# A change to a kernel

A Trainium2 kernel in Tile for eight cores. Each change is traced through the code before it is run; then its result is given, and at the end why.

## The inputs

From the reference program:

~~~python
D_MODEL = 1024
BATCH = 1
SEQ = 1024
DEPTH = 1
CHUNK = 64
Q_BLOCK = 128
HEAD_DIM = D_MODEL // 16
N_HEADS_DIFF = D_MODEL // 256
N_HEADS_SB = D_MODEL // 128
DIFF_QK_WIDTH = N_HEADS_DIFF * 2 * HEAD_DIM
DIFF_V_WIDTH = N_HEADS_DIFF * 2 * HEAD_DIM
SB_WIDTH = N_HEADS_SB * HEAD_DIM
N_BRANCHES = 2
IN_WIDTH = 2 * DIFF_QK_WIDTH + DIFF_V_WIDTH + 3 * SB_WIDTH + N_BRANCHES * D_MODEL
D_FF = ((8 * D_MODEL // 3 + 255) // 256) * 256
CONV_WIDTH = 3
N_BUCKETS = 32
MAX_DISTANCE = 128
NORM_EPS = 1e-6
kernel_name = "hybrid_diff_stickbreak_convffn_block"
_drawn_inputs = setup_float32
def setup_float32(seed: int = 0) -> dict:
    key = jax.random.key(0)
    ks = jax.random.split(key, 20)
    f32 = jnp.float32
    nrm = lambda k, shape, s: jax.random.normal(k, shape, f32) * s
    return {
        "x": nrm(ks[0], (BATCH, SEQ, D_MODEL), 1.0),
        "norm_mix_g": 1.0 + nrm(ks[1], (DEPTH, D_MODEL), 0.02),
        "w_in": nrm(ks[2], (DEPTH, D_MODEL, IN_WIDTH), D_MODEL ** -0.5),
        "diff_lambda_q1": nrm(ks[3], (DEPTH, HEAD_DIM), 0.1),
        "diff_lambda_k1": nrm(ks[4], (DEPTH, HEAD_DIM), 0.1),
        "diff_lambda_q2": nrm(ks[5], (DEPTH, HEAD_DIM), 0.1),
        "diff_lambda_k2": nrm(ks[6], (DEPTH, HEAD_DIM), 0.1),
        "diff_subln_g": 1.0 + nrm(ks[7], (DEPTH, 2 * HEAD_DIM), 0.02),
        "rel_bias": nrm(ks[8], (N_BUCKETS, N_HEADS_DIFF), 0.5),
        "w_branch_diff": nrm(ks[9], (DEPTH, DIFF_V_WIDTH, D_MODEL), DIFF_V_WIDTH ** -0.5),
        "w_branch_sb": nrm(ks[10], (DEPTH, SB_WIDTH, D_MODEL), SB_WIDTH ** -0.5),
        "w_out": nrm(ks[11], (DEPTH, D_MODEL, D_MODEL), D_MODEL ** -0.5),
        "norm_ffn_g": 1.0 + nrm(ks[12], (DEPTH, D_MODEL), 0.02),
        "w_ffn_up": nrm(ks[13], (DEPTH, D_MODEL, 2 * D_FF), D_MODEL ** -0.5),
        "ffn_conv_w": nrm(ks[14], (DEPTH, CONV_WIDTH, D_FF), CONV_WIDTH ** -0.5),
        "ffn_conv_b": nrm(ks[15], (DEPTH, D_FF), 0.02),
        "w_ffn_down": nrm(ks[16], (DEPTH, D_FF, D_MODEL), D_FF ** -0.5),
        "norm_final_g": 1.0 + nrm(ks[17], (D_MODEL,), 0.02),
    }
def setup_float32(seed=0):
    import zlib
    import numpy as np
    out = dict(_drawn_inputs(seed))
    spreads = {}
    factors = {'norm_mix_g': 2.876,
     'diff_lambda_q1': 4.769,
     'diff_lambda_k1': 3.463,
     'diff_lambda_q2': 8.0,
     'diff_subln_g': 6.245,
     'norm_ffn_g': 4.03,
     'ffn_conv_b': 5.586,
     'norm_final_g': 2.871}
    for name, (base, spread) in spreads.items():
        noise = np.random.default_rng([zlib.crc32(name.encode()), seed]).standard_normal(out[name].shape)
        drawn = base * np.exp(spread * noise) if base else spread * noise
        out[name] = __import__('jax').numpy.asarray(drawn.astype(out[name].dtype))
    for name, factor in factors.items():
        out[name] = (out[name] * factor).astype(out[name].dtype)
    return out
def setup_inputs():
    return {k: jnp.asarray(v).astype(jnp.bfloat16) for k, v in setup_float32(0).items()}
~~~

## The kernel

This version passes the check below. Parts that the changes do not touch are left out, as marked.

~~~python
import contextlib
import math
import numpy as np
import concourse.bass as bass
from concourse import mybir
from concourse.replica_groups import get_cc_xor_peer_info
BF = mybir.dt.bfloat16
F32 = mybir.dt.float32
ACT = mybir.ActivationFunctionType
ALU = mybir.AluOpType
AX = mybir.AxisListType
ET = mybir.EngineType
D = 1024
S = 1024
FF = 2816
FH = FF // 2
NT = FH // 128
EPS = 1e-6
NEG = -30000.0
GROUP = [list(range(8))]
# ... lines 21 to 29 left out
def carve(region, off, shape, dt=BF):
    n = (2 if dt == F32 else 1) * int(np.prod(shape))
    v = region[:, off : off + n]
    if dt == F32:
        v = v.bitcast(F32)
    if len(shape) > 1:
        names = "abc"[: len(shape)]
        v = v.rearrange("p (%s) -> p %s" % (" ".join(names), " ".join(names)), **{k: d for k, d in zip(names, shape)})
    return v
def kernel(tc, ins, outs):
    nc = tc.nc
    pid = nc.partition_id()
    par = pid % 2
    out = outs[0][0]
    x = ins["x"][0]
    w_in = ins["w_in"][0]
    wup = ins["w_ffn_up"][0]
    wdown = ins["w_ffn_down"][0]
# ... lines 48 to 51 left out
    onehot_d = nc.inline_tensor(onehot, name="onehot_tab")
    with contextlib.ExitStack() as es:
        const = es.enter_context(tc.sbuf_pool(name="const", bufs=1))
        wts = es.enter_context(tc.sbuf_pool(name="wts", bufs=1))
        act = es.enter_context(tc.sbuf_pool(name="act", bufs=1))
        work = es.enter_context(tc.sbuf_pool(name="work", bufs=2))
        small = es.enter_context(tc.sbuf_pool(name="small", bufs=4))
        dram = es.enter_context(tc.tile_pool(name="dram", bufs=1, space=bass.MemoryType.DRAM))
        psum1 = contextlib.ExitStack()
        ps1 = psum1.enter_context(tc.psum_pool(name="ps1", bufs=1))
        def psA(shape=(128, 512), dt=F32):
            return ps1.tile(list(shape), dt, name="psA", tag="A", bufs=4)
        def psS(shape=(128, 1024), dt=F32):
            return ps1.tile(list(shape), dt, name="psS", tag="S", bufs=2)
        RA = act.tile([128, 8192], BF, name="RA")
        RB = act.tile([128, 8192], BF, name="RB")
        wgm = wts.tile([128, 16384], BF, name="wgm")
        wbx = wts.tile([128, 16384], BF, name="wbx")
        wq = wts.tile([128, 8, 128], BF, name="wq")
        wk = wts.tile([128, 8, 128], BF, name="wk")
        wv = wts.tile([128, 8, 192], BF, name="wv")
        wa = wts.tile([128, 8, FH], BF, name="wa")
        wb = wts.tile([128, 8, FH], BF, name="wb")
        wg = carve(wgm, 0, [8, 2048])
        wbd = carve(wbx, 0, [4, D])
        wbs = carve(wbx, 4096, [4, D])
        wo = carve(wbx, 8192, [8, D])
        wdn = carve(wbx, 0, [NT, D])
        xs = [carve(RA, j * D, [D]) for j in range(8)]
        hT = carve(RB, 0, [8, S])
        qT = act.tile([128, S], BF, name="qT")
        kd = act.tile([128, S], BF, name="kd")
        ks = act.tile([128, S], BF, name="ks")
        V = act.tile([128, 8, 192], BF, name="V")
        dV = act.tile([128, 8, 64], BF, name="dV")
        sp0 = act.tile([128, 2048], BF, name="sp0")
        tg = act.tile([128, 2048], BF, name="tg")
        asum = [carve(tg, 0, [4, 512]), carve(RA, 0, [8, 512])]
        sp = [carve(sp0, 0, [4, 512]), carve(RB, 2048, [8, 512])]
        E = [carve(RB, 6144, [4, 512]), carve(RA, 4096, [8, 512])]
        snd = act.tile([128, 8, 192], BF, name="snd")
        rcv = act.tile([128, 8, 192], BF, name="rcv")
        hown = act.tile([128, 8, 128], BF, name="hown")
        h2own = act.tile([128, 8, 132], BF, name="h2own")
        h2par = act.tile([128, 8, 132], BF, name="h2par")
        lst = act.tile([128, 8, 2], BF, name="lst")
        hx = act.tile([128, 8, 3, 2], BF, name="hx")
        hrem = act.tile([128, 8, 2], BF, name="hrem")
        dpsx = act.tile([128, 2, 512], BF, name="dpsx")
        dpsy = act.tile([128, 2, 512], BF, name="dpsy")
        dprx = [act.tile([128, 512], BF, name=f"dprx{h}") for h in range(2)]
        dpry = [act.tile([128, 512], BF, name=f"dpry{h}") for h in range(2)]
# ... lines 104 to 117 stand in the diff
        brsrc = bass.AP(tensor=bdr[:].tensor, offset=bdr[:].offset, ap=[[1, 128], [1, 256]])
# ... lines 119 to 127 stand in the diff
            (wk[:, :, 0:64], wcols(pid * 64 + 512, 64)),
            (wk[:, :, 64:128], wcols(pid * 64 + 2048, 64)),
            (xs[4], x[512:640, :]),
            (xs[5], x[640:768, :]),
            (xs[6], x[768:896, :]),
            (xs[7], x[896:1024, :]),
        ]:
            nc.sync.dma_start(dst, src)
        ones = const.tile([128, 128], BF, name="ones")
        nc.vector.memset(ones[:], 1.0)
        ident = const.tile([128, 128], BF, name="ident")
        jrev = const.tile([128, 128], BF, name="jrev")
        tri = const.tile([128, 128], BF, name="tri")
        shf = const.tile([128, 128], BF, name="shf")
        shl = const.tile([128, 128], BF, name="shl")
        for dst, op, base, step in (
            (ident, ALU.is_equal, 0, -1),
            (jrev, ALU.is_equal, -127, 1),
            (tri, ALU.is_ge, 0, -1),
            (shf, ALU.is_equal, 1, -1),
            (shl, ALU.is_equal, -127, -1),
        ):
            nc.gpsimd.affine_select(
                out=dst[:], in_=ones[:], compare_op=op, fill=0.0, base=base, pattern=[[step, 128]], channel_multiplier=1
            )
        nc.vector.tensor_tensor(shf[:], shf[:], ident[:], ALU.subtract)
        mhalf = const.tile([128, 4], F32, name="mhalf")
# ... lines 155 to 263 stand in the diff
            nc.tensor.matmul(pd[:], shf[:], V[:, j0 : j0 + 4, 128:192], start=True, stop=False)
            if j0 == 0:
                nc.tensor.matmul(pd[:, 1:4, :], shl[:], V[:, 0:3, 128:192], start=False, stop=True)
            else:
                nc.tensor.matmul(pd[:], shl[:], V[:, j0 - 1 : j0 + 3, 128:192], start=False, stop=True)
            nc.vector.tensor_copy(dV[:, j0 : j0 + 4, :], pd[:])
        def sb_z(h, i):
            nb = 4 * (h + 1)
            q0 = max(i * 128 - 512 * h, 0)
            pz = psA()
            nc.tensor.matmul(
                pz[:, q0:512], ks[:, i * 128 : (i + 1) * 128], qT[:, 512 * h + q0 : 512 * (h + 1)], start=True, stop=True
            )
            nc.scalar.activation(sp[h][:, i, q0:512], pz[:, q0:512], ACT.Softplus)
            if i >= 4 * h:
                blk = sp[h][:, i, q0 : q0 + 128]
                nc.gpsimd.affine_select(
                    out=blk, in_=blk, compare_op=ALU.is_gt, fill=0.0, base=0, pattern=[[1, 128]], channel_multiplier=-1
                )
            if i < nb - 1:
                a0 = max((i + 1) * 128 - 512 * h, 0)
                a1 = max((i + 2) * 128 - 512 * h, 0)
                if a1 > a0:
                    nc.vector.tensor_copy(asum[h][:, i, a0:a1], sp[h][:, i + 1, a0:a1])
                if a1 < 512:
                    nc.vector.tensor_tensor(
                        asum[h][:, i, a1:512], asum[h][:, i + 1, a1:512], sp[h][:, i + 1, a1:512], ALU.add
                    )
        def sb_e(h, i):
            nb = 4 * (h + 1)
            q0 = max(i * 128 - 512 * h, 0)
            a0 = max((i + 1) * 128 - 512 * h, 0)
            pc = psA()
            nc.tensor.matmul(pc[:, q0:512], tri[:], sp[h][:, i, q0:512], start=True, stop=i == nb - 1)
            if i < nb - 1:
                nc.tensor.matmul(pc[:, a0:512], ones[:], asum[h][:, i, a0:512], start=False, stop=True)
            nc.scalar.activation(E[h][:, i, q0:512], pc[:, q0:512], ACT.Exp, scale=-1.0)
            if i >= 4 * h:
                blk = E[h][:, i, q0 : q0 + 128]
                nc.gpsimd.affine_select(
                    out=blk, in_=blk, compare_op=ALU.is_ge, fill=0.0, base=0, pattern=[[1, 128]], channel_multiplier=-1
                )
# ... lines 306 to 313 stand in the diff
            s = psS()
            b0 = max(n - 256, 0)
            for c0 in range(0, n, 512):
                c1 = min(n, c0 + 512)
                nc.tensor.matmul(
                    s[:, c0:c1], qT[:, j * 128 : (j + 1) * 128], kd[:, c0:c1], start=True, stop=False, skip_group_check=True
                )
                lo, hi = max(c0, b0), c1
                if lo < hi:
                    off = 256 - (n - lo)
                    nc.tensor.matmul(
                        s[:, lo:hi], jrev[:], brev[:, off : off + hi - lo], start=False, stop=True, skip_group_check=True
# ... lines 326 to 373 stand in the diff
        nc.vector.tensor_copy(cols[:], vt[:, 0:64])
# ... lines 375 to 425 stand in the diff
            tc.collective(
                replica_groups=GROUP,
                alternate_barrier_sems=True,
                shared_outs=[h2par[:], hrem[:], *(b[:] for b in dprx + dpry), gat],
                sems=9,
# ... lines 431 to 469 stand in the diff
        ox = [psB(), psB()]
# ... lines 471 to 476 stand in the diff
                fs = slice((4 * c + i) * 128, (4 * c + i + 1) * 128)
                nc.tensor.matmul(pm[:, i, :], m1[:, 0, fs], ident[:], start=True, stop=False)
                nc.tensor.matmul(pm[:, i, :], m1[:, 1, fs], ident[:], start=False, stop=True)
            nc.scalar.copy(mT[:, 4 * c : 4 * c + 4, :], pm[:])
        for k0 in (0, 4):
            for c in range(2):
                for k in range(k0, k0 + 4):
                    nc.tensor.matmul(
# ... lines 485 to 512 stand in the diff
            p = get_cc_xor_peer_info(arm.logical, 1)
            cc.remote_dma(
                h2par[:], h2own[:], remote_sem=sa, pid=p.peer_pid, routing_id=p.peer_routing_id, dma_engine_mask=p.peer_dma_mask
            )
            if c % 2 == 1 and c < 7:
                for d in (c + 1, c + 2):
                    p = get_cc_xor_peer_info(arm.logical, c ^ d)
                    m = p.peer_dma_mask
                    cc.remote_dma(
                        hrem[:], lst[:], remote_sem=sh, pid=p.peer_pid, routing_id=p.peer_routing_id, dma_engine_mask=m & -m
                    )
            cc.wait_inc(sa, 16, acquire=[h2par[:]])
            if c >= 2:
                cc.wait_inc(sh, 1, acquire=[hrem[:]])
        gfin = carve(RA, 7168, [D])
        nc.sync.dma_start(gfin, ins["norm_final_g"].rearrange("(o d) -> o d", o=1).broadcast_to([128, D]))
# ... lines 529 to 534 stand in the diff
        nc.vector.tensor_copy(h2par[:, :, 0:2], hx[:, :, bass.ds(par, 1), :].rearrange("p k o c -> p k (o c)"))
        nc.vector.tensor_copy(h2par[:, :, 130:132], hx[:, :, bass.ds(par + 1, 1), :].rearrange("p k o c -> p k (o c)"))
        for c in range(2):
            cs = slice(c * 512, (c + 1) * 512)
            nc.vector.scalar_tensor_tensor(x1[:, cs], ox[c][:], 0.5, xo[:, cs], ALU.mult, ALU.add)
        gl = carve(wgm, 8192, [NT, 2, 128], BF)
        ups = {}
        def up_own(t):
            fs = slice(t * 128, (t + 1) * 128)
            pa, pb = psB((128, 2, 130)), psB((128, 2, 130))
            ups[t] = (pa, pb)
            for ps, w in ((pa, wa), (pb, wb)):
                v = ps[:].rearrange("p a b -> p (a b)")
                for k in range(8):
                    nc.tensor.matmul(v[:, 132:260], w[:, k, fs], h2own[:, k, 2:130], start=k == 0, stop=k == 7)
        def up_par(t):
            fs = slice(t * 128, (t + 1) * 128)
            pa, pb = ups[t]
            for ps, w in ((pa, wa), (pb, wb)):
# ... lines 554 to 556 left out
            c1 = carve(RB, 512 * (t % 2), [2, 128], F32)
            nc.scalar.activation(c1, pa[:, :, 2:130], ACT.Identity, bias=cbcol(t), scale=cwcol(2, t))
            c2 = carve(RB, 1024 + 512 * (t % 2), [2, 128], F32)
            nc.vector.scalar_tensor_tensor(c2, pa[:, :, 1:129], cwcol(1, t), c1, ALU.mult, ALU.add)
            c3 = carve(RB, 2048 + 512 * (t % 2), [2, 128], F32)
            nc.vector.scalar_tensor_tensor(c3, pa[:, :, 0:128], cwcol(0, t), c2, ALU.mult, ALU.add)
            g1 = carve(RB, 3072 + 256 * (t % 2), [2, 128], BF)
            nc.scalar.activation(g1, c3, ACT.Gelu)
            nc.vector.tensor_tensor(gl[:, t, :, :], g1, pb[:, :, 2:130], ALU.mult)
# ... lines 566 to 569 left out
        for t in range(3, NT):
            up_own(t)
            up_par(t)
        dx = [psB(), psB()]
        dy = [psB(), psB()]
        def down(dst, part, c, slot):
            for t in range(NT):
                nc.tensor.matmul(
                    dst[c][:],
                    gl[:, t, bass.ds(slot, 1), :].rearrange("p o f -> p (o f)"),
                    wdn[:, t, c * 512 : (c + 1) * 512],
                    start=t == 0,
                    stop=t == NT - 1,
                )
            nc.scalar.copy(part[:, c, :], dst[c][:])
        def finalize(dd, got, y, f):
            sy = small.tile([128, 2], F32, name="sy")
            for c in range(2):
                cs = slice(c * 512, (c + 1) * 512)
                nc.vector.tensor_tensor(y[:, cs], dd[c][:], x1[:, cs], ALU.add)
                nc.vector.tensor_tensor(y[:, cs], y[:, cs], got[c][:], ALU.add)
                nc.scalar.activation(junk[:, cs], y[:, cs], ACT.Square, accum_out=sy[:, c : c + 1])
            s2 = small.tile([128, 2], F32, name="s2")
            nc.vector.tensor_scalar(s2[:, 0:1], sy[:, 0:1], 1.0 / D, EPS, ALU.mult, ALU.add)
            nc.vector.scalar_tensor_tensor(s2[:, 1:2], sy[:, 1:2], 1.0 / D, s2[:, 0:1], ALU.mult, ALU.add)
            r2 = rstd_from(s2[:, 1:2])
            for c in range(2):
                cs = slice(c * 512, (c + 1) * 512)
                nc.vector.scalar_tensor_tensor(f[:, cs], y[:, cs], r2[:], gfin[:, cs], ALU.mult, ALU.mult)
        def to_rank0(cc, arm, c, dst, src, sem):
            p = get_cc_xor_peer_info(arm.logical, c)
            cc.remote_dma(dst, src, remote_sem=sem, pid=p.peer_pid, routing_id=p.peer_routing_id, dma_engine_mask=p.peer_dma_mask)
        def rank0_total(arm, ranks):
            return sum(get_cc_xor_peer_info(arm.logical + r, r).peer_dma_mask.bit_count() for r in ranks)
        for c in range(2):
            down(dx, dpsx, c, par)
        for arm in tc.SwitchCoreId([ET.Pool], n=128):
            c = arm.logical % 8
            p = get_cc_xor_peer_info(arm.logical, 1)
            for h in range(2):
                if c % 2 == 0:
                    cc.remote_dma(
                        dprx[h][:], dpsx[:, h, :], remote_sem=(sd0, sd1)[h], pid=p.peer_pid, routing_id=p.peer_routing_id, dma_engine_mask=p.peer_dma_mask
                    )
                else:
                    cc.wait_inc((sd0, sd1)[h], 16, acquire=[dprx[h][:]])
        yx = carve(RB, 5120, [D], F32)
# ... lines 617 to 624 left out
        for arm in tc.SwitchCoreId([ET.Pool], n=128):
            c = arm.logical % 8
            p = get_cc_xor_peer_info(arm.logical, 1)
            for h in range(2):
                if c % 2 == 1:
                    cc.remote_dma(
                        dpry[h][:], dpsy[:, h, :], remote_sem=(se0, se1)[h], pid=p.peer_pid, routing_id=p.peer_routing_id, dma_engine_mask=p.peer_dma_mask
                    )
                else:
                    cc.wait_inc((se0, se1)[h], 16, acquire=[dpry[h][:]])
            if c == 0:
                cc.wait_inc(sgx, rank0_total(arm, (1, 3, 5, 7)), acquire=[gat])
# ... lines 637 to 649 left out
        for h in range(2):
            hs = slice(h * 512, (h + 1) * 512)
            for arm in tc.SwitchCoreId([ET.Pool], n=128):
                if arm.logical % 8 == 0:
                    cc.wait_inc((sgy, sgz)[h], rank0_total(arm, (2, 4, 6)), acquire=[gat[:, 2:8, hs]])
            nc.sync.dma_start(orows[0, :, 1:4, hs], grows[:, 0, 1:4, hs])
        coll.close()
~~~

## The check

Each version is built for the chip and then run in the instruction-level simulator with its race detector on. The run must end, and the outputs must be finite and agree with the reference within bounds. A version can fail by a data race, a semaphore race, a deadlock, NaN or inf, wrong values, a read of memory that it has not written, or a refusal by the build. The simulator fills memory that was never written with NaN and refuses most reads of bytes that still belong to an earlier tile. Tile gives a tile its slot at its first write; tiles of one tag take their slots in the order in which the code first writes them, while other ready work may be reordered; a deadlock over slots is found when the kernel is built. The race detector takes semaphore waits and drains, with what follows from them, as order. Queue order serves between TensorE's matmuls and transposes, except in the row-tile case below; on another engine it does not order a compute instruction's write after an earlier compute instruction's read, whatever the distance. It also counts as data races, when nothing orders them, two engines on one PSUM bank and 32-partition quadrant, reads included; two matmuls from different row tiles of one tiling mode into one bank and quadrant; and two Pool instructions in which different Q7 cores both read or both write the same 16 partitions, the cores being counted from each operand's start partition. A wait on an engine's compute instruction covers its earlier compute instructions. Most reads of SBUF or PSUM bytes last written under another tensor's name are refused, padding included.

## Change 1, to the kernel above

~~~diff
--- before.py
+++ after.py
@@ -104,14 +104,17 @@
         x1 = carve(RA, 4096, [D], F32)
         junk = act.tile([128, D], BF, name="junk")
         rb = carve(snd[:].rearrange("p a b -> p (a b)"), 0, [512], F32)
+        manual = contextlib.ExitStack()
+        manual.enter_context(tc.manual_schedule(engines={ET.PE, ET.Activation, ET.DVE, ET.Pool, ET.SP}))
         def wcols(off, n):
             return w_in[:, bass.ds(off, n)].rearrange("(k p) c -> p k c", p=128)
         gmr = const.tile([8, 128], BF, name="gmr")
         nc.gpsimd.dma_start(gmr[:], ins["norm_mix_g"][0].rearrange("(t f) -> t f", f=128))
         relb = const.tile([32, 1], BF, name="relb")
         nc.gpsimd.dma_start(relb[:], ins["rel_bias"][:, :])
-        oh = const.tile([32, 384], F32, name="oh")
-        nc.gpsimd.dma_start(oh[:], onehot_d[:, :])
+        ohf = carve(tg, 0, [384], F32)[0:32, :]
+        nc.gpsimd.dma_start(ohf, onehot_d[:, :])
+        oh = const.tile([32, 384], BF, name="oh")
         bdr = dram.tile([1, 384], BF, name="bdr")
         bvec = const.tile([1, 384], BF, name="bvec")
         brev = const.tile([128, 256], BF, name="brev")
@@ -119,9 +122,9 @@
         for dst, src in [
             (xs[0], x[0:128, :]),
             (xs[1], x[128:256, :]),
+            (xs[2], x[256:384, :]),
             (wv[:, :, 0:128], wcols((pid // 2) * 128 + 1024, 128)),
             (wv[:, :, 128:192], wcols(pid * 64 + 2560, 64)),
-            (xs[2], x[256:384, :]),
             (xs[3], x[384:512, :]),
             (wq[:, :, 0:64], wcols(pid * 64, 64)),
             (wq[:, :, 64:128], wcols(pid * 64 + 1536, 64)),
@@ -155,109 +158,71 @@
         nc.vector.memset(mhalf[:], -0.5)
         nc.vector.memset(kd[64:128, :], 0.0)
         nc.vector.memset(ks[0:64, :], 0.0)
-        nc.vector.memset(hrem[:], 0.0)
-        for b in dprx + dpry:
-            nc.vector.memset(b[:], 0.0)
-        nc.vector.memset(h2own[:], 0.0)
+        vecs = const.tile([128, 128], BF, name="vecs")
+        nc.gpsimd.memset(vecs[:], 0.0)
         warm = psA((128, 128))
-        for _ in range(20):
+        for _ in range(24):
             nc.tensor.matmul(warm[:], ones[:], ones[:], start=True, stop=True)
         gt = psA((128, 8), BF)
         nc.tensor.transpose(gt[:], gmr[:], ident[0:8, 0:8])
         gmc = const.tile([128, 8], F32, name="gmc")
         nc.vector.tensor_copy(gmc[:], gt[:])
-        relf = const.tile([32, 1], F32, name="relf")
-        nc.vector.tensor_copy(relf[:], relb[:])
-        bps = psA((1, 384))
-        nc.tensor.matmul(bps[:], relf[:], oh[:], start=True, stop=True)
-        nc.scalar.copy(bvec[:], bps[:])
-        nc.sync.dma_start(bdr[:], bvec[:])
-        nc.sync.dma_start(brev[:], brsrc)
         def rstd_from(t, width=1):
             r = small.tile([128, width], F32, name="rs_b")
             nc.gpsimd.tensor_tensor(r[:], t, mhalf[:, 0:width], ALU.pow)
             return r
-        for c in range(8):
-            nc.sync.dma_start(
-                wg[:, :, c * 256 : (c + 1) * 256],
-                w_in[:, 3072 + c * 256 : 3072 + (c + 1) * 256].rearrange("(k p) c -> p k c", p=128),
-            )
-        vecs = const.tile([128, 128], BF, name="vecs")
-        nc.gpsimd.memset(vecs[:], 0.0)
-        cw = ins["ffn_conv_w"][0]
-        for j in range(3):
-            nc.sync.dma_start(
-                vecs[j * NT : (j + 1) * NT, :],
-                cw[j, bass.ds(par * FH, FH)].rearrange("(t f) -> t f", f=128),
-            )
-        nc.sync.dma_start(
-            vecs[33:44, :], ins["ffn_conv_b"][0, bass.ds(par * FH, FH)].rearrange("(t f) -> t f", f=128)
-        )
-        nc.sync.dma_start(vecs[52:60, :], ins["norm_ffn_g"][0].rearrange("(t f) -> t f", f=128))
-        nc.sync.dma_start(vecs[60:61, :], ins["diff_subln_g"][:, :])
-        lamv = const.tile([128, 4, 64], BF, name="lamv")
-        for n, nm in enumerate(("diff_lambda_q1", "diff_lambda_k1", "diff_lambda_q2", "diff_lambda_k2")):
-            nc.sync.dma_start(lamv[:, n, :], ins[nm][0:1, :].broadcast_to([128, 64]))
-        for w, nm in ((wbs, "w_branch_sb"), (wbd, "w_branch_diff")):
-            for k in range(0, 4, 2):
-                nc.sync.dma_start(
-                    w[:, k : k + 2, :], ins[nm][0, k * 128 : (k + 2) * 128, :].rearrange("(k p) c -> p k c", p=128)
-                )
-        for k in range(0, 8, 2):
-            nc.sync.dma_start(
-                wo[:, k : k + 2, :], ins["w_out"][0, k * 128 : (k + 2) * 128, :].rearrange("(k p) c -> p k c", p=128)
-            )
-        def load_up(t0, t1):
-            n = (t1 - t0) * 128
-            for w, base in ((wa, 0), (wb, FF)):
-                nc.sync.dma_start(
-                    w[:, :, t0 * 128 : t1 * 128],
-                    wup[:, bass.ds(par * FH + (base + t0 * 128), n)].rearrange("(k p) c -> p k c", p=128),
-                )
-        load_up(0, 2)
-        load_up(2, 4)
         rs = const.tile([128, 8], F32, name="rs")
-        dhi = [None] * 8
-        dlo = [None] * 8
-        def x_tile(j):
-            pt = psS((128, 8, 128), BF)
+        pts = {}
+        pvs = {}
+        dhl = [None] * 8
+        def x_in(j):
+            pts[j] = psS((128, 8, 128), BF)
             for k in range(8):
-                nc.tensor.transpose(pt[:, k, :], xs[j][:, k * 128 : (k + 1) * 128], ident[:])
-            nc.vector.tensor_tensor(
-                hT[:, :, j * 128 : (j + 1) * 128], pt[:], gmc[:].unsqueeze(2).broadcast_to([128, 8, 128]), ALU.mult
-            )
+                nc.tensor.transpose(pts[j][:, k, :], xs[j][:, k * 128 : (k + 1) * 128], ident[:])
             ssq = small.tile([128, 1], F32, name="ssq")
             nc.scalar.activation(junk[:], xs[j][:], ACT.Square, accum_out=ssq[:])
+            nc.vector.tensor_tensor(
+                hT[:, :, j * 128 : (j + 1) * 128],
+                pts.pop(j)[:],
+                gmc[:].unsqueeze(2).broadcast_to([128, 8, 128]),
+                ALU.mult,
+            )
             t = small.tile([128, 1], F32, name="rs_a")
             nc.gpsimd.tensor_scalar(t[:], ssq[:], 1.0 / D, EPS, ALU.mult, ALU.add)
             nc.gpsimd.tensor_tensor(rs[:, j : j + 1], t[:], mhalf[:, 0:1], ALU.pow)
+        def diag(j):
             hi = work.tile([128, 128], BF, name="dhi", bufs=4)
+            lo = work.tile([128, 128], BF, name="dlo", bufs=4)
             nc.vector.tensor_scalar(hi[:], ident[:], rs[:, j : j + 1], None, ALU.mult)
-            lo = work.tile([128, 128], BF, name="dlo", bufs=4)
             nc.vector.scalar_tensor_tensor(lo[:], ident[:], rs[:, j : j + 1], hi[:], ALU.mult, ALU.subtract)
-            dhi[j], dlo[j] = hi, lo
-        def v_tile(j):
-            pv = psA((128, 192))
+            dhl[j] = (hi, lo)
+        def v_mm(j):
+            pvs[j] = psA((128, 192))
             for k in range(8):
-                nc.tensor.matmul(pv[:], hT[:, k, j * 128 : (j + 1) * 128], wv[:, k, :], start=k == 0, stop=k == 7)
-            nc.scalar.activation(V[:, j, :], pv[:], ACT.Identity, scale=rs[:, j : j + 1])
-        def qk_half(h):
-            c0 = h * 512
+                nc.tensor.matmul(pvs[j][:], hT[:, k, j * 128 : (j + 1) * 128], wv[:, k, :], start=k == 0, stop=k == 7)
+        def v_out(j):
+            nc.scalar.activation(V[:, j, :], pvs.pop(j)[:], ACT.Identity, scale=rs[:, j : j + 1])
+        def rb_half(h):
             pr = psA()
             for t in range(4):
-                j = 4 * h + t
-                nc.tensor.matmul(pr[:, t * 128 : (t + 1) * 128], ones[:], dhi[j][:], start=True, stop=False)
-                nc.tensor.matmul(pr[:, t * 128 : (t + 1) * 128], ones[:], dlo[j][:], start=False, stop=True)
+                for n in range(2):
+                    nc.tensor.matmul(
+                        pr[:, t * 128 : (t + 1) * 128], ones[:], dhl[4 * h + t][n][:], start=n == 0, stop=n == 1
+                    )
             nc.scalar.copy(rb, pr[:])
-            pq = psA()
-            for k in range(8):
-                nc.tensor.matmul(pq[:], wq[:, k, :], hT[:, k, c0 : c0 + 512], start=k == 0, stop=k == 7)
-            nc.vector.scalar_tensor_tensor(qT[:, c0 : c0 + 512], pq[:], 0.125, rb, ALU.mult, ALU.mult)
+        def k_half(h):
+            c0 = h * 512
             pk = psA()
             for k in range(8):
                 nc.tensor.matmul(pk[:], wk[:, k, :], hT[:, k, c0 : c0 + 512], start=k == 0, stop=k == 7)
             nc.vector.tensor_tensor(ks[64:128, c0 : c0 + 512], pk[64:128, :], rb[64:128, :], ALU.mult)
             nc.vector.tensor_tensor(kd[0:64, c0 : c0 + 512], pk[0:64, :], rb[0:64, :], ALU.mult)
+        def q_half(h):
+            c0 = h * 512
+            pq = psA()
+            for k in range(8):
+                nc.tensor.matmul(pq[:], wq[:, k, :], hT[:, k, c0 : c0 + 512], start=k == 0, stop=k == 7)
+            nc.vector.scalar_tensor_tensor(qT[:, c0 : c0 + 512], pq[:], 0.125, rb, ALU.mult, ALU.mult)
         def dv_half(h):
             j0 = 4 * h
             pd = psA((128, 4, 64))
@@ -306,8 +271,8 @@
         def sb_pv(j):
             h, c = j // 4, (j % 4) * 128
             po = psA((128, 64))
-            for i in range(j + 1):
-                nc.tensor.matmul(po[:], E[h][:, i, c : c + 128], dV[:, i, :], start=i == 0, stop=i == j)
+            for i in range(j, -1, -1):
+                nc.tensor.matmul(po[:], E[h][:, i, c : c + 128], dV[:, i, :], start=i == j, stop=i == 0)
             nc.vector.tensor_tensor(snd[:, j, 128:192], po[:], V[:, j, 128:192], ALU.add)
         def diff_s(j):
             n = (j + 1) * 128
@@ -326,48 +291,140 @@
                     )
             nm = small.tile([128, 1], F32, name="nm")
             nc.vector.tensor_reduce(nm[:], s[:, 0:n], AX.X, ALU.max, negate=True)
+            return s, nm
+        def diff_exp(j, s, nm):
+            n = (j + 1) * 128
             p = work.tile([128, S], BF, name="p")
             rsum = small.tile([128, 1], F32, name="rsum")
             nc.scalar.activation(p[:, 0:n], s[:, 0:n], ACT.Exp, bias=nm[:], accum_out=rsum[:])
             return p, rsum
-        def diff_pv(j, p, rsum):
-            ri = small.tile([128, 1], F32, name="ri")
-            nc.vector.reciprocal(ri[:], rsum[:])
+        def diff_t(j, p, rsum):
             pt = psA((128, 8, 128), BF)
             for i in range(j + 1):
                 nc.tensor.transpose(pt[:, i, :], p[:, i * 128 : (i + 1) * 128], ident[:])
             pT = work.tile([128, 8, 128], BF, name="pT")
             nc.vector.tensor_copy(pT[:, 0 : j + 1, :], pt[:, 0 : j + 1, :])
+            ri = small.tile([128, 1], F32, name="ri")
+            nc.vector.reciprocal(ri[:], rsum[:])
+            return pT, ri
+        def diff_pv(j, pT, ri):
             po = psA((128, 128))
             for i in range(j + 1):
                 nc.tensor.matmul(po[:], pT[:, i, :], V[:, i, 0:128], start=i == 0, stop=i == j)
             nc.vector.tensor_scalar(snd[:, j, 0:128], po[:], ri[:], None, ALU.mult)
-        def gate_mm(c):
-            pg = psA()
+        def gate_mm(pg, c):
             for k in range(8):
-                nc.tensor.matmul(pg[:], hown[:, k, :], wg[:, k, c * 512 : (c + 1) * 512], start=k == 0, stop=k == 7)
-            return pg
-        def gate_act(c, pg):
-            nc.scalar.activation(tg[:, c * 512 : (c + 1) * 512], pg[:], ACT.Tanh, scale=rhalf[:])
-        x_tile(0)
-        for j in range(8):
-            if j < 7:
-                x_tile(j + 1)
-            v_tile(j)
-            if j == 3:
-                qk_half(0)
-                dv_half(0)
-            if j > 3:
-                sb_z(0, 7 - j)
-        qk_half(1)
+                nc.tensor.matmul(
+                    pg[:, (c % 2) * 512 : (c % 2 + 1) * 512],
+                    hown[:, k, :],
+                    wg[:, k, c * 512 : (c + 1) * 512],
+                    start=k == 0,
+                    stop=k == 7,
+                    skip_group_check=True,
+                )
+        x_in(0)
+        x_in(1)
+        nc.gpsimd.tensor_copy(oh[:], ohf)
+        x_in(2)
+        v_mm(0)
+        bps = psA((1, 384))
+        nc.tensor.matmul(bps[:], relb[:], oh[:], start=True, stop=True)
+        nc.scalar.copy(bvec[:], bps[:])
+        def load_wg(c):
+            nc.sync.dma_start(
+                wg[:, :, c * 256 : (c + 1) * 256],
+                w_in[:, 3072 + c * 256 : 3072 + (c + 1) * 256].rearrange("(k p) c -> p k c", p=128),
+            )
+        nc.sync.dma_start(bdr[:], bvec[:])
+        load_wg(0)
+        load_wg(1)
+        nc.sync.dma_start(brev[:], brsrc)
+        for c in range(2, 8):
+            load_wg(c)
+        cw = ins["ffn_conv_w"][0]
+        for j in range(3):
+            nc.sync.dma_start(
+                vecs[j * NT : (j + 1) * NT, :],
+                cw[j, bass.ds(par * FH, FH)].rearrange("(t f) -> t f", f=128),
+            )
+        nc.sync.dma_start(
+            vecs[33:44, :], ins["ffn_conv_b"][0, bass.ds(par * FH, FH)].rearrange("(t f) -> t f", f=128)
+        )
+        nc.sync.dma_start(vecs[52:60, :], ins["norm_ffn_g"][0].rearrange("(t f) -> t f", f=128))
+        nc.sync.dma_start(vecs[60:61, :], ins["diff_subln_g"][:, :])
+        lamv = const.tile([128, 4, 64], BF, name="lamv")
+        for n, nm in enumerate(("diff_lambda_q1", "diff_lambda_k1", "diff_lambda_q2", "diff_lambda_k2")):
+            nc.sync.dma_start(lamv[:, n, :], ins[nm][0:1, :].broadcast_to([128, 64]))
+        for w, nm in ((wbs, "w_branch_sb"), (wbd, "w_branch_diff")):
+            for k in range(0, 4, 2):
+                nc.sync.dma_start(
+                    w[:, k : k + 2, :], ins[nm][0, k * 128 : (k + 2) * 128, :].rearrange("(k p) c -> p k c", p=128)
+                )
+        for k in range(0, 8, 2):
+            nc.sync.dma_start(
+                wo[:, k : k + 2, :], ins["w_out"][0, k * 128 : (k + 2) * 128, :].rearrange("(k p) c -> p k c", p=128)
+            )
+        def load_up(t0, t1):
+            n = (t1 - t0) * 128
+            for w, base in ((wa, 0), (wb, FF)):
+                nc.sync.dma_start(
+                    w[:, :, t0 * 128 : t1 * 128],
+                    wup[:, bass.ds(par * FH + (base + t0 * 128), n)].rearrange("(k p) c -> p k c", p=128),
+                )
+        load_up(0, 2)
+        x_in(3)
+        v_mm(1)
+        v_out(0)
+        v_mm(2)
+        v_out(1)
+        v_mm(3)
+        v_out(2)
+        for j in range(4):
+            diag(j)
+        rb_half(0)
+        v_out(3)
+        q_half(0)
+        k_half(0)
+        dv_half(0)
+        x_in(4)
+        x_in(5)
+        sb_z(0, 3)
+        v_mm(4)
+        v_out(4)
+        x_in(6)
+        sb_z(0, 2)
+        v_mm(5)
+        v_out(5)
+        x_in(7)
+        sb_z(0, 1)
+        v_mm(6)
+        v_out(6)
+        sb_z(0, 0)
+        v_mm(7)
+        v_out(7)
         nc.vector.tensor_copy(hown[:], hT[:, :, bass.ds(pid * 128, 128)])
+        for j in range(4, 8):
+            diag(j)
+        rb_half(1)
+        q_half(1)
+        k_half(1)
         rhalf = const.tile([128, 1], F32, name="rhalf")
         nc.vector.tensor_scalar(rhalf[:], rs[:, bass.ds(pid, 1)], 0.5, None, ALU.mult)
-        dv_half(1)
+        gp = psS()
+        gate_mm(gp, 0)
         coll = contextlib.ExitStack()
         cc = coll.enter_context(
             tc.collective(replica_groups=GROUP, alternate_barrier_sems=True, shared_outs=[rcv[:]], sems=1)
         )
+        for i in range(7, 3, -1):
+            sb_z(1, i)
+        gate_mm(gp, 1)
+        nc.vector.memset(brev[64:128, 192:256], NEG)
+        for i in range(3, -1, -1):
+            sb_z(1, i)
+        dv_half(1)
+        sts = {}
+        sts[0] = diff_s(0)
         vt = psA((128, 128), BF)
         nc.tensor.transpose(vt[:], vecs[:], ident[:])
         cols = const.tile([128, 64], F32, name="cols")
@@ -375,51 +432,61 @@
         nc.vector.tensor_scalar(cols[:, 60:61], cols[:, 60:61], 0.8, None, ALU.mult)
         cwcol = lambda j, t: cols[:, j * NT + t : j * NT + t + 1]
         cbcol = lambda t: cols[:, 33 + t : 34 + t]
-        nc.vector.memset(brev[64:128, 192:256], NEG)
-        for i in range(7, -1, -1):
-            sb_z(1, i)
-        pg0 = gate_mm(0)
         lp = const.tile([128, 2, 64], F32, name="lp")
-        nc.vector.tensor_tensor(lp[:, 0, :], lamv[:, 0, :], lamv[:, 1, :], ALU.mult)
-        nc.vector.tensor_tensor(lp[:, 1, :], lamv[:, 2, :], lamv[:, 3, :], ALU.mult)
+        nc.gpsimd.tensor_tensor(lp[:, 0, :], lamv[:, 0, :], lamv[:, 1, :], ALU.mult)
+        nc.gpsimd.tensor_tensor(lp[:, 1, :], lamv[:, 2, :], lamv[:, 3, :], ALU.mult)
         ls = const.tile([128, 2], F32, name="ls")
         nc.vector.tensor_reduce(ls[:], lp[:], AX.X, ALU.add)
-        sts = {}
-        for i in range(3, -1, -1):
-            sb_e(0, i)
-        gate_act(0, pg0)
-        sts[0] = diff_s(0)
+        sb_e(0, 3)
+        sb_e(0, 2)
+        nc.scalar.activation(tg[:, 0:D], gp[:], ACT.Tanh, scale=rhalf[:])
+        sb_e(0, 1)
         sts[1] = diff_s(1)
+        sts[0] = diff_exp(0, *sts[0])
+        sb_e(0, 0)
         le = const.tile([128, 2], F32, name="le")
         nc.scalar.activation(le[:], ls[:], ACT.Exp)
         nlam = const.tile([128, 1], F32, name="nlam")
-        nc.vector.tensor_tensor(nlam[:], le[:, 1:2], le[:, 0:1], ALU.subtract)
-        nc.vector.tensor_scalar(nlam[:], nlam[:], -0.2, None, ALU.add)
+        nc.gpsimd.tensor_tensor(nlam[:], le[:, 1:2], le[:, 0:1], ALU.subtract)
+        nc.gpsimd.tensor_scalar(nlam[:], nlam[:], -0.2, None, ALU.add)
         for j in range(8):
-            if 2 <= j + 2 < 8:
+            if j + 2 < 8:
                 sts[j + 2] = diff_s(j + 2)
+            if j == 6:
+                sts[7] = diff_exp(7, *sts[7])
             sb_e(1, 7 - j)
-            diff_pv(j, *sts.pop(j))
-            if j < 4:
-                sb_pv(j)
-            if j == 3:
-                gate_act(1, gate_mm(1))
+            if j < 6:
+                sts[j + 1] = diff_exp(j + 1, *sts[j + 1])
+            sts[j] = diff_t(j, *sts[j])
+            if j:
+                diff_pv(j - 1, *sts.pop(j - 1))
+                if j <= 4:
+                    sb_pv(j - 1)
+        diff_pv(7, *sts.pop(7))
         for j in range(4, 8):
             sb_pv(j)
         inc = cc.remote_dma_broadcast_einops(rcv[:], snd[:], remote_sem=cc.sems[0], rearrange="R p S f -> S p R f")
         cc.wait_inc(cc.sems[0], inc, acquire=[rcv[:]])
         coll.close()
-        xo = carve(RA, 2048, [D])
+        xo = carve(snd[:].rearrange("p a b -> p (a b)"), 0, [D])
         nc.sync.dma_start(xo, x[bass.ds(pid * 128, 128), :])
+        load_up(2, 4)
         load_up(4, 6)
         load_up(6, 8)
         load_up(8, 11)
-        gate_act(2, gate_mm(2))
-        gate_act(3, gate_mm(3))
-        psum1.close()
-        ps2 = es.enter_context(tc.psum_pool(name="ps2", bufs=1))
-        def psB(shape=(128, 512), dt=F32):
-            return ps2.tile(list(shape), dt, name="psB", tag="B", bufs=8)
+        nc.gpsimd.memset(hrem[:], 0.0)
+        nc.gpsimd.memset(h2own[:], 0.0)
+        for b in dprx + dpry:
+            nc.gpsimd.memset(b[:], 0.0)
+        gp = psS()
+        gate_mm(gp, 2)
+        nc.scalar.activation(tg[:, D : D + 512], gp[:, 0:512], ACT.Tanh, scale=rhalf[:])
+        yT = carve(RB, 3072, [8, 128], BF)
+        pt2 = psA((128, 4, 128), BF)
+        for i in range(4):
+            nc.tensor.transpose(pt2[:, i, :], rcv[:, 2 * i : 2 * i + 2, 128:192], ident[:])
+        nc.scalar.copy(yT[:, 4:8, :], pt2[:])
+        gate_mm(gp, 3)
         gat = carve(wgm, 0, [8, D], BF)
         coll = contextlib.ExitStack()
         cc = coll.enter_context(
@@ -431,39 +498,37 @@
             )
         )
         sa, sh, sd0, sd1, se0, se1, sgx, sgy, sgz = cc.sems
-        ysb = carve(RB, 2560, [8, 64], BF)
-        nc.gpsimd.tensor_copy(ysb, rcv[:, :, 128:192])
         rv = rcv[:].rearrange("p (h n) f -> p h n f", n=2)
         od = carve(RB, 0, [4, 128], F32)
         nc.vector.scalar_tensor_tensor(od, rv[:, :, 1, 0:128], nlam[:], rv[:, :, 0, 0:128], ALU.mult, ALU.add)
         sq = carve(RB, 1024, [4, 128], F32)
         s4 = small.tile([128, 4], F32, name="s4")
+        for i in range(2, 4):
+            nc.scalar.activation(sq[:, i, :], od[:, i, :], ACT.Square, accum_out=s4[:, i : i + 1])
         nc.vector.tensor_tensor(sq[:, 0:2, :], od[:, 0:2, :], od[:, 0:2, :], ALU.mult)
         nc.vector.tensor_reduce(s4[:, 0:2], sq[:, 0:2, :], AX.X, ALU.add)
-        for i in range(2, 4):
-            nc.scalar.activation(sq[:, i, :], od[:, i, :], ACT.Square, accum_out=s4[:, i : i + 1])
         t4 = small.tile([128, 4], F32, name="t4")
         nc.vector.tensor_scalar(t4[:], s4[:], 1.0 / 128, EPS, ALU.mult, ALU.add)
         r4 = rstd_from(t4[:], 4)
         ydn = carve(RB, 2048, [4, 128], BF)
         nc.vector.tensor_tensor(ydn, od, r4[:].unsqueeze(2).broadcast_to([128, 4, 128]), ALU.mult)
-        yT = carve(RB, 3072, [8, 128], BF)
-        pt2 = psB((128, 4, 128), BF)
-        for i in range(4):
-            nc.tensor.transpose(pt2[:, i, :], ysb[:, 2 * i : 2 * i + 2, :], ident[:])
-        nc.scalar.copy(yT[:, 4:8, :], pt2[:])
+        nc.scalar.activation(tg[:, D + 512 : D + 1024], gp[:, 512:1024], ACT.Tanh, scale=rhalf[:])
+        psum1.close()
+        ps2 = es.enter_context(tc.psum_pool(name="ps2", bufs=1))
+        def psB(shape=(128, 512), dt=F32):
+            return ps2.tile(list(shape), dt, name="psB", tag="B", bufs=8)
         bs = [psB(), psB()]
         bd = [psB(), psB()]
         def branch(dst, w, c, o):
             for i in range(4):
                 nc.tensor.matmul(dst[c][:], yT[:, o + i, :], w[:, i, c * 512 : (c + 1) * 512], start=i == 0, stop=i == 3)
         branch(bs, wbs, 0, 4)
+        branch(bs, wbs, 1, 4)
         pt1 = psB((128, 4, 128), BF)
         for i in range(4):
             nc.tensor.transpose(pt1[:, i, :], ydn[:, i, :], ident[:])
         nc.vector.tensor_scalar(yT[:, 0:4, :], pt1[:], cols[:, 60:61], None, ALU.mult)
         branch(bd, wbd, 0, 0)
-        branch(bs, wbs, 1, 4)
         branch(bd, wbd, 1, 0)
         m1 = carve(RB, 4096, [2, D], BF)
         mT = carve(RA, 6144, [8, 128], BF)
@@ -471,6 +536,8 @@
         for c in range(2):
             cs = slice(c * 512, (c + 1) * 512)
             nc.vector.scalar_tensor_tensor(m1[:, 0, cs], tg[:, 1024 + c * 512 : 1536 + c * 512], 1.0, bs[c][:], ALU.add, ALU.mult)
+        for c in range(2):
+            cs = slice(c * 512, (c + 1) * 512)
             nc.vector.scalar_tensor_tensor(m1[:, 1, cs], tg[:, cs], 1.0, bd[c][:], ALU.add, ALU.mult)
             pm = psB((128, 4, 128))
             for i in range(4):
@@ -485,28 +552,34 @@
                         ox[c][:], mT[:, k, :], wo[:, k, c * 512 : (c + 1) * 512], start=k == 0, stop=k == 7
                     )
         x1b = carve(RA, 7168, [2, 512], BF)
-        sx = small.tile([128, 2], F32, name="sx")
-        for c in range(2):
-            cs = slice(c * 512, (c + 1) * 512)
-            nc.vector.scalar_tensor_tensor(x1b[:, c, :], ox[c][:], 0.5, xo[:, cs], ALU.mult, ALU.add)
-            nc.scalar.activation(junk[:, cs], x1b[:, c, :], ACT.Square, accum_out=sx[:, c : c + 1])
-        s1 = small.tile([128, 2], F32, name="s1")
+        sx = small.tile([128, 3], F32, name="sx")
+        for n, (c, o, w) in enumerate(((0, 0, 512), (1, 0, 256), (1, 256, 256))):
+            nc.vector.scalar_tensor_tensor(
+                x1b[:, c, o : o + w], ox[c][:, o : o + w], 0.5, xo[:, c * 512 + o : c * 512 + o + w], ALU.mult, ALU.add
+            )
+            nc.scalar.activation(junk[:, 0:w], x1b[:, c, o : o + w], ACT.Square, accum_out=sx[:, n : n + 1])
+        s1 = small.tile([128, 3], F32, name="s1")
         nc.vector.tensor_scalar(s1[:, 0:1], sx[:, 0:1], 1.0 / D, EPS, ALU.mult, ALU.add)
-        nc.vector.scalar_tensor_tensor(s1[:, 1:2], sx[:, 1:2], 1.0 / D, s1[:, 0:1], ALU.mult, ALU.add)
-        r1 = rstd_from(s1[:, 1:2])
+        for n in (1, 2):
+            nc.vector.scalar_tensor_tensor(s1[:, n : n + 1], sx[:, n : n + 1], 1.0 / D, s1[:, n - 1 : n], ALU.mult, ALU.add)
+        r1 = rstd_from(s1[:, 2:3])
+        warm = psB((128, 128))
+        for _ in range(24):
+            nc.tensor.matmul(warm[:], ones[:], ones[:], start=True, stop=True)
         dg = const.tile([128, 128], BF, name="dg")
         nc.vector.tensor_scalar(dg[:], ident[:], r1[:], None, ALU.mult)
-        ph = [psB((128, 4, 128)), psB((128, 4, 128))]
-        for k in range(8):
-            nc.tensor.matmul(
-                ph[k // 4][:, k % 4, :], x1b[:, k // 4, (k % 4) * 128 : (k % 4 + 1) * 128], dg[:], start=True, stop=True
-            )
+        ph = [psB((128, 4, 128)), psB((128, 4, 128)), psB((128, 128))]
+        hslot = {k: ph[0][:, k, :] for k in range(4)}
+        hslot.update({k: ph[1][:, k - 5, :] for k in range(5, 8)})
+        hslot[4] = ph[2][:]
+        for k in (0, 5, 1, 2, 3, 6, 7, 4):
+            nc.tensor.matmul(hslot[k], x1b[:, k // 4, (k % 4) * 128 : (k % 4 + 1) * 128], dg[:], start=True, stop=True)
         for k in range(5, 8):
-            nc.scalar.activation(h2own[:, k, 2:130], ph[1][:, k - 4, :], ACT.Identity, scale=cols[:, 52 + k : 53 + k])
+            nc.scalar.activation(h2own[:, k, 2:130], hslot[k], ACT.Identity, scale=cols[:, 52 + k : 53 + k])
         nc.vector.tensor_tensor(
             h2own[:, 0:4, 2:130], ph[0][:], cols[:, 52:56].unsqueeze(2).broadcast_to([128, 4, 128]), ALU.mult
         )
-        nc.vector.tensor_scalar(h2own[:, 4, 2:130], ph[1][:, 0, :], cols[:, 56:57], None, ALU.mult)
+        nc.vector.tensor_scalar(h2own[:, 4, 2:130], hslot[4], cols[:, 56:57], None, ALU.mult)
         nc.vector.tensor_copy(lst[:], h2own[:, :, 128:130])
         for arm in tc.SwitchCoreId([ET.Pool], n=128):
             c = arm.logical % 8
@@ -529,6 +602,7 @@
         for t0 in range(0, NT, 2):
             t1 = min(t0 + 2, NT)
             nc.sync.dma_start(wdn[:, t0:t1, :], wdown[t0 * 128 : t1 * 128, :].rearrange("(t p) c -> p t c", p=128))
+        manual.close()
         nc.vector.tensor_copy(hx[:, :, 0, :], lst[:])
         nc.vector.tensor_copy(hx[:, :, 1, :], hrem[:])
         nc.vector.tensor_copy(hx[:, :, 2, :], h2par[:, :, 128:130])
~~~

### Trace

1. Hunks in order.
 - Setup: `manual_schedule` is entered for five engines. The one-hot table lands in `ohf`, an F32 view of `tg`, and `oh` becomes BF.
 - SP loads: `xs[2]` moves earlier.
 - First phase: the memsets of `hrem`, `dprx`, `dpry` and `h2own` leave. `x_tile`, `v_tile` and `qk_half` split into `x_in`, `diag`, `v_mm`, `v_out`, `rb_half`, `q_half` and `k_half`.
 - `sb_pv`: descending loop.
 - Attention: `diff_s`, `diff_exp`, `diff_t` and `diff_pv` are split. `gate_mm` writes halves of one psS tile `gp`, and a single Tanh writes `tg[:, 0:D]`.
 - After the first collective: `xo` moves from RA to `snd`, the memsets move to Pool, and `ysb` goes.
 - Mix and norm: branch order changes, `sx` has three parts, `ph` has three tiles, and there is a second warm-up.
 - `manual.close()` follows the `wdn` loads.

2. One-hot path. `nc.gpsimd.dma_start(ohf, onehot_d[:, :])` fills bytes 0..1535 of `tg` on 32 partitions, and `nc.gpsimd.tensor_copy(oh[:], ohf)` reads them under the same tile name. Both are SBUF operands, which Pool may access. The matmul has K=32, M=1, N=384, with both operands BF. The table contents are left out. The later writer of these bytes is `asum[0]` in `sb_z(0, 2)` onwards, after the copy in code order, so Tile records that dependency. This part closes.

3. psA slots (four). The first takers are `warm`, `gt`, `pv0` and `bps`. `v_mm(1)` then needs one of the finished slots: `warm` has no reader and `gt` is freed by the `gmc` copy. `v_mm(3)` can use the slot of `pv0`, freed by `v_out(0)`, written two calls earlier. `pr` can follow `bps` (read by the `bvec` copy) or `pv1`. No request precedes in program order the release it needs, so there is no cycle here.

4. psS slots (two tiles, two banks each). `x_in(2)` needs the slot of `pts[0]`, whose only reader is the DVE multiply inside `x_in(0)`. Later `gp` and `s0` occupy both. `diff_s(1)` needs a slot; the Tanh on `gp` stands before it, so it gets that one. At j=0 `diff_s(2)` takes `s0`, freed by `diff_exp(0)`. At j=5 `diff_s(7)` takes `s5`, freed by `diff_exp(5)` at j=4. At j=6 `diff_exp(7)` finds `(s, nm)`, and at j=7 `diff_t(7)` finds `(p, rsum)`. The slot chain closes.

5. `p` and `pT` (two each). `p(j+1)` needs the slot of `p(j-1)`, freed in `diff_t(j-1)` one iteration earlier; `p7` at j=6 uses the slot of `p5`, freed at j=5. `pT(j)` follows `diff_pv(j-2)`, run in iteration j-1. These close.

6. `sb_pv` reversed: at j=0 i=0 has both start and stop; at j=5 i runs 5..0, start at 5, stop at 0. The same terms are summed. E rows up to j are written before use, since the j=4..7 calls follow all eight `sb_e(1, ...)`. Closed.

7. Tanh into `tg`. Does the wider, earlier write meet a live occupant? The printed definition is `asum = [carve(tg, 0, [4, 512]), carve(RA, 0, [8, 512])]`. So `asum[0]` row 0 is `tg` columns 0..511, row 1 is 512..1023, row 2 is 1024..1535. The new order is:
 `sb_e(0, 3)`
 `sb_e(0, 2)`
 `nc.scalar.activation(tg[:, 0:D], gp[:], ACT.Tanh, scale=rhalf[:])`
 `sb_e(0, 1)` ... `sb_e(0, 0)`.
 With D=1024 the Tanh covers rows 0 and 1 whole.

8. The calls by hand, h=0, nb=4. i=3: `i < nb - 1` is false, so no `asum` is read. i=2: a0=384, it reads row 2, `tg` 1408..1535, outside the Tanh range. i=1: a0=256, `nc.tensor.matmul(pc[:, a0:512], ones[:], asum[h][:, i, a0:512], ...)` reads `tg` 768..1023. i=0: a0=128, it reads `tg` 128..511. Both ranges were written by Tanh earlier in program order, and nothing rewrites `asum[0]` between: its only writer is `sb_z(0, ...)`, finished before `rb_half(1)`.

9. Could the schedule still run those two reads before the Tanh? The Tanh is traced first, so Tile sees a write followed by an overlapping read of one tile and makes the matmul wait. That settles it as an ordered read of wrong contents, on every schedule. It is no race, no unwritten read and no foreign tile name, since everything is `tg`. The earlier version called `gate_act(0, pg0)` after the whole `sb_e(0, i)` loop and `gate_act(1, ...)` later still.

10. Size of the damage. For key blocks 0 and 1 of the first query half, the sum of later softplus masses is replaced by a column sum of 128 tanh values, each in [-1, 1]. Such sums are of order ten with either sign, where the true sums are positive softplus totals. `E[0]` rows 0 and 1 become `exp(-(tri part + that sum))`: large in some columns. The bound of 128 could in principle exceed the exponent range, but sums of mixed signs stay far below 88, and the tri part is non-negative. The values are finite and wrong. `sb_pv(0)` to `sb_pv(3)` carry them to queries 0..511 of every head, then into the output.

11. `xo` in `snd`. `nc.sync.dma_start(xo, ...)` overwrites bytes that `remote_dma_broadcast_einops(rcv[:], snd[:], ...)` read. `cc.wait_inc(cc.sems[0], inc, acquire=[rcv[:]])` names the arrival of peers' data, not the end of this core's sends. Whether Tile waits for the send's local completion before a write of `snd` is its own tracking of reads; the general rule is that it records write-after-read on tiles. The printed lines show no bypass, so this stays a smaller risk of a race.

12. Memsets on Pool. `hrem`, `h2own`, `dprx` and `dpry` are written before the second `tc.collective`, which lists `hrem`, `dprx` and `dpry` in `shared_outs`, and before peers can send. All start at partition 0, so the Q7 split is the same for each. Closed. `vecs` is zeroed before its row DMAs; closed.

13. Remaining places. `gate_mm(gp, 3)` writes the second bank while Tanh reads the first; the Trainium skill's PSUM page makes collisions a matter of bank and quadrant, so they are apart. `yT` at RB 3072..4095 overwrites `sp[1]`, last read by `sb_e(1, 0)`. The three `sx` parts cover 512+256+256 columns. `hslot` maps k=5..7 to `ph[1]` slots 0..2 and k=4 to `ph[2]`; all are written before being read, and the fourth slot of `ph[1]` is never read. psB tiles turn over behind finished readers. SBUF shrinks with BF `oh` and no `relf`.

14. Weighing: the Tanh over `asum[0]` rows 0 and 1 is certain on every schedule and gives finite wrong numbers. The `snd` reuse is only possible and would show as a race. The forecast is a mismatch against the reference.

Verdict before the run: it gives wrong values (chance of passing: 5 in 100).

### Result

The version was refused by the build.

~~~text
AssertionError: matmul: the stationary operand (lhsT) lowers to [[1536, 128], [192, 2], [1, 64]], which must be a [K, M] pattern with exactly one free dimension (got 3 dims including the partition dim); slice or rearrange lhsT so its free dims merge (the compiler back end: "RHS AP can only have one free dimension")
~~~

## Why change 1 failed

Another version passed the same check. Against the failing version (the hunks that bear on the fault; 2 others are left out):

~~~diff
--- before.py
+++ after.py
@@ -89,8 +89,10 @@
         asum = [carve(tg, 0, [4, 512]), carve(RA, 0, [8, 512])]
         sp = [carve(sp0, 0, [4, 512]), carve(RB, 2048, [8, 512])]
         E = [carve(RB, 6144, [4, 512]), carve(RA, 4096, [8, 512])]
-        snd = act.tile([128, 8, 192], BF, name="snd")
-        rcv = act.tile([128, 8, 192], BF, name="rcv")
+        snd = act.tile([128, 8, 128], BF, name="snd")
+        rcv = act.tile([128, 8, 128], BF, name="rcv")
+        snds = act.tile([128, 8, 64], BF, name="snds")
+        rcvs = act.tile([128, 8, 64], BF, name="rcvs")
         hown = act.tile([128, 8, 128], BF, name="hown")
         h2own = act.tile([128, 8, 132], BF, name="h2own")
         h2par = act.tile([128, 8, 132], BF, name="h2par")
@@ -273,7 +275,7 @@
             po = psA((128, 64))
             for i in range(j, -1, -1):
                 nc.tensor.matmul(po[:], E[h][:, i, c : c + 128], dV[:, i, :], start=i == j, stop=i == 0)
-            nc.vector.tensor_tensor(snd[:, j, 128:192], po[:], V[:, j, 128:192], ALU.add)
+            nc.vector.tensor_tensor(snds[:, j, :], po[:], V[:, j, 128:192], ALU.add)
         def diff_s(j):
             n = (j + 1) * 128
             s = psS()
@@ -414,7 +416,7 @@
         gate_mm(gp, 0)
         coll = contextlib.ExitStack()
         cc = coll.enter_context(
-            tc.collective(replica_groups=GROUP, alternate_barrier_sems=True, shared_outs=[rcv[:]], sems=1)
+            tc.collective(replica_groups=GROUP, alternate_barrier_sems=True, shared_outs=[rcvs[:], rcv[:]], sems=2)
         )
         for i in range(7, 3, -1):
             sb_z(1, i)
@@ -439,11 +441,11 @@
         nc.vector.tensor_reduce(ls[:], lp[:], AX.X, ALU.add)
         sb_e(0, 3)
         sb_e(0, 2)
+        sb_e(0, 1)
+        sb_e(0, 0)
         nc.scalar.activation(tg[:, 0:D], gp[:], ACT.Tanh, scale=rhalf[:])
-        sb_e(0, 1)
         sts[1] = diff_s(1)
         sts[0] = diff_exp(0, *sts[0])
-        sb_e(0, 0)
         le = const.tile([128, 2], F32, name="le")
         nc.scalar.activation(le[:], ls[:], ACT.Exp)
         nlam = const.tile([128, 1], F32, name="nlam")
@@ -452,21 +454,25 @@
         for j in range(8):
             if j + 2 < 8:
                 sts[j + 2] = diff_s(j + 2)
-            if j == 6:
-                sts[7] = diff_exp(7, *sts[7])
-            sb_e(1, 7 - j)
-            if j < 6:
+            for i in ((7, 6), (5, 4), (3,), (2,), (1,), (0,), (), ())[j]:
+                sb_e(1, i)
+            if j < 7:
                 sts[j + 1] = diff_exp(j + 1, *sts[j + 1])
             sts[j] = diff_t(j, *sts[j])
             if j:
                 diff_pv(j - 1, *sts.pop(j - 1))
                 if j <= 4:
                     sb_pv(j - 1)
+            if j == 6:
+                for i in range(4, 8):
+                    sb_pv(i)
+                incs = cc.remote_dma_broadcast_einops(
+                    rcvs[:], snds[:], remote_sem=cc.sems[0], rearrange="R p S f -> S p R f"
+                )
         diff_pv(7, *sts.pop(7))
-        for j in range(4, 8):
-            sb_pv(j)
-        inc = cc.remote_dma_broadcast_einops(rcv[:], snd[:], remote_sem=cc.sems[0], rearrange="R p S f -> S p R f")
-        cc.wait_inc(cc.sems[0], inc, acquire=[rcv[:]])
+        inc = cc.remote_dma_broadcast_einops(rcv[:], snd[:], remote_sem=cc.sems[1], rearrange="R p S f -> S p R f")
+        cc.wait_inc(cc.sems[0], incs, acquire=[rcvs[:]])
+        cc.wait_inc(cc.sems[1], inc, acquire=[rcv[:]])
         coll.close()
         xo = carve(snd[:].rearrange("p a b -> p (a b)"), 0, [D])
         nc.sync.dma_start(xo, x[bass.ds(pid * 128, 128), :])
@@ -484,7 +490,7 @@
         yT = carve(RB, 3072, [8, 128], BF)
         pt2 = psA((128, 4, 128), BF)
         for i in range(4):
-            nc.tensor.transpose(pt2[:, i, :], rcv[:, 2 * i : 2 * i + 2, 128:192], ident[:])
+            nc.tensor.transpose(pt2[:, i, :], rcvs[:, 2 * i : 2 * i + 2, :], ident[:])
         nc.scalar.copy(yT[:, 4:8, :], pt2[:])
         gate_mm(gp, 3)
         gat = carve(wgm, 0, [8, D], BF)
~~~

The change drops the Pool copy `nc.gpsimd.tensor_copy(ysb, rcv[:, :, 128:192])` and transposes the received buffer directly: `nc.tensor.transpose(pt2[:, i, :], rcv[:, 2 * i : 2 * i + 2, 128:192], ident[:])`. The data of a transpose is the stationary operand.

`rcv` is `[128, 8, 192]`, so a partition's row is 8 × 192 = 1536 elements. The slice takes 2 blocks 192 apart and 64 contiguous elements of each, which is the message's `[[1536, 128], [192, 2], [1, 64]]`. The outer step of 192 differs from the inner run of 64, so the two free dims cannot merge. The deciding rule comes from the message: lhsT must be a [K, M] pattern with exactly one free dimension. No other printed stationary operand has these steps; the `V` slices with step 192 in `dv_half` are moving operands.

In the earlier kernel `ysb = carve(RB, 2560, [8, 64], BF)` protected the call: its blocks are 64 apart, so two of them merge into one run of 128.

The repair gives the stick-breaking half its own `snds` and `rcvs`, `[128, 8, 64]`; `snds` is filled in `sb_pv` and sent to the peers' `rcvs` on its own semaphore. `rcvs[:, 2 * i : 2 * i + 2, :]` then has steps 64 and 1, which merge into 128 contiguous elements. This cures the operand itself.

On a chip. The build refuses this version, so no program exists and nothing reaches a chip.

The trace in hindsight. Step 1 noted that `ysb` goes, but no later step visited the transposes that now read `rcv` in its place. Step 13 treated only the destination, `yT`, and passed over `rcv[:, 2 * i : 2 * i + 2, 128:192]` as an operand. No step worked out the pattern of that slice as a stationary operand. The printed shape `[128, 8, 192]` against a 64-wide slice shows two unmergeable free dims, while `ysb` was compact.

The fault of steps 7 to 9 is present in the code, though the build stopped first, so its effect is not run. Tanh overwrites `asum[0]` rows 0 and 1 before `sb_e(0, 1)` and `sb_e(0, 0)` read them. The passing version does not have it: Tanh there follows both calls.

Step 10 overstates the reach. The corrupted reads start at column 256 for row 1 and 128 for row 0, so `sb_pv(0)` is untouched and queries 128 to 511 suffer, in the stick-breaking heads. Its magnitudes are unproved.

Two details of closed steps are also wrong, without effect on their conclusions. In step 2 the one-hot bytes are `tg` columns 0..767, and `sb_z(0, 2)` and `sb_z(0, 1)` write only 1408..1535 and 768..1023, so the first `asum[0]` write over them is in `sb_z(0, 0)`, at columns 128..511. In step 3 `v_out(0)` stands three calls before `v_mm(3)`, not two.

To carry over. When a change removes a staging copy before a TensorE transpose or matmul, work out the [step, count] pattern of the new stationary operand and check that its free dims merge into one.
